# A change to a kernel

A Trainium2 kernel in Tile. Each change is traced through the code before it is run; then its result is given, and at the end why.

## The inputs

From the reference program:

~~~python
D_MODEL = 1024
BATCH = 1
SEQ = 2048
DEPTH = 1
CHUNK = 64
D_S5 = D_MODEL // 2
D_RWKV = D_MODEL - D_S5
S5_GROUP = 16
S5_GROUPS = D_S5 // S5_GROUP
S5_STATE = 64
RWKV_HEAD = 64
RWKV_HEADS = D_RWKV // RWKV_HEAD
W_RANK = 64
A_RANK = 64
G_RANK = 128
N_RW_COLS = 3 * D_RWKV + W_RANK + A_RANK + G_RANK
N_PROJ = D_S5 + N_RW_COLS
D_FF = 4 * D_MODEL
RMS_EPS = 1e-6
GN_EPS = 64e-5
DT_MIN = 1e-3
DT_MAX = 1e-1
kernel_name = "hymba_s5_rwkv7_sandwich_block"
_first_inputs = setup_inputs
_narrow_inputs = setup_inputs
~~~

The reference program's inputs, by name, type and shape:

~~~text
x: float32 [1, 2048, 1024]
g_pre_mix: float32 [1, 1024]
w_in: float32 [1, 1024, 2304]
s5_lam_re: float32 [1, 32, 64]
s5_lam_im: float32 [1, 32, 64]
s5_log_dt: float32 [1, 32]
s5_b_re: float32 [1, 32, 64, 16]
s5_b_im: float32 [1, 32, 64, 16]
s5_c_re: float32 [1, 32, 16, 64]
s5_c_im: float32 [1, 32, 16, 64]
s5_d: float32 [1, 512]
s5_w_glu: float32 [1, 512, 512]
s5_b_glu: float32 [1, 512]
rw_mu: float32 [1, 1792]
rw_w0: float32 [1, 512]
rw_w_up: float32 [1, 64, 512]
rw_a0: float32 [1, 512]
rw_a_up: float32 [1, 64, 512]
rw_g_up: float32 [1, 128, 512]
rw_k_k: float32 [1, 512]
rw_k_a: float32 [1, 512]
rw_r_k: float32 [1, 8, 64]
rw_gn_w: float32 [1, 512]
rw_gn_b: float32 [1, 512]
w_out: float32 [1, 1024, 1024]
g_post_mix: float32 [1, 1024]
g_pre_mlp: float32 [1, 1024]
w_ff_up: float32 [1, 1024, 4096]
w_ff_down: float32 [1, 4096, 1024]
g_post_mlp: float32 [1, 1024]
~~~

## The kernel

This version passes the check below. Parts that the changes do not touch are left out, as marked.

~~~python
import collections
import heapq
import math
from contextlib import ExitStack
import numpy as np
import concourse.bass as bass
import concourse.tile as tile
from concourse import mybir
F32 = mybir.dt.float32
F32R = mybir.dt.float32r
I32 = mybir.dt.int32
AF = mybir.ActivationFunctionType
ALU = mybir.AluOpType
AX = mybir.AxisListType
PSUM = bass.MemoryType.PSUM
DRAM = bass.MemoryType.DRAM
SEQ, DM, DFF = 2048, 1024, 4096
BLK = 512
NB = SEQ // BLK
HALF = 1024
C64 = 64
NH = 8
RMS_EPS, GN_EPS = 1e-6, 64e-5
E05 = math.exp(-0.5)
PCOL = {}
# ... lines 26 to 30 left out
NPAR = _o
EX_B, EX_RA, EX_RB = -6.610679816538895, 0.004348557921863183, 0.5657593955319018
EX_F, EX_G = -0.04339110492076334, 0.2880761163037704
KC = {"exb": EX_B, "exrb": EX_RB, "exg": EX_G, "one": 1.0}
KCOL = {n: i for i, n in enumerate(KC)}
KCOL["sgn"] = len(KC)
NK = len(KC) + 1
CO = {}
# ... lines 39 to 43 left out
NCON = _o
def constants():
    c = np.zeros((128, NCON), np.float32)
    p = np.arange(128)
    def put(n, v):
        o, w = CO[n]
        c[:, o:o + w] = v
    put("ident", np.eye(128))
    put("ones", 1.0)
    put("bd", (p[:, None] // 64) == (p[None] // 64))
    s = p[:, None] % 64
    t = np.arange(64)[None]
    put("mask", np.concatenate([s < t, s <= t], 1))
    d = np.zeros((8, 65))
    d[:, 0] = 1
    put("d1", d.reshape(1, 520))
    put("i0", np.eye(16).reshape(1, 256))
    kc = np.zeros((128, NK))
    for n, v in KC.items():
        kc[:, KCOL[n]] = v
    kc[:64, KCOL["sgn"]] = 1
    kc[64:, KCOL["sgn"]] = -1
    put("kc", kc)
    return c
MAGIC = 1.5 * 2.0 ** 23
LN2_HI, LN2_LO = 0.693145751953125, 1.4286068203094173e-06
PI2 = 6.28125, 0.0019350051879882812, 3.019916050561733e-07
P2H, P2L = 6.2831854820251465, -1.748455600074497e-07
class Engine:
    def __init__(self, chip, name, eng):
        self.chip, self.name, self.eng = chip, name, eng
    def __getattr__(self, op):
        def f(*args, **kw):
            outs, ins = [], []
            for i, v in enumerate(args):
                if isinstance(v, bass.AP):
                    (ins if i else outs).append(v)
            for k, v in kw.items():
                if isinstance(v, bass.AP):
                    (outs if k in ("out", "accum_out") else ins).append(v)
            if self.chip.peek is not None:
                self.chip.peek.append((self.name, outs, ins))
                return
            getattr(self.eng, op)(*args, **kw)
            self.chip.count(self.name, op, outs, ins, kw)
        return f
class Chip:
    def __init__(self, nc):
        self.nc, self.peek = nc, None
        self.free, self.ready, self.used = collections.defaultdict(float), {}, {}
        for n in ("tensor", "vector", "scalar", "gpsimd", "sync"):
            setattr(self, n, Engine(self, n, getattr(nc, n)))
        self.last, self.cols = 0.0, collections.defaultdict(float)
        self.log, self.label = [], None
    def price(self, e, op, outs, ins, kw):
        n = max(x.free_size() for x in outs[:1] + ins)
        psum = any(x.space == PSUM for x in ins)
        if e == "tensor":
            if op == "transpose":
                return 0.84 * outs[0].free_size()
            n = kw["rhs"].free_size()
            return 0.42 * n if kw["rhs"].dtype == F32R else 1.68 * max(n, kw["lhsT"].free_size())
        if e == "vector":
            if op == "reciprocal":
                return 70 + 6.25 * n
            two = psum or op not in ("tensor_scalar", "tensor_copy", "memset")
            return 66 + (1.04 if two else 0.53) * n
        if e == "scalar":
            return (50 if psum else 93) + 0.835 * n + 90 * isinstance(kw.get("bias", kw.get("scale")), bass.AP)
        if e == "gpsimd":
            return 150.0 * n if kw.get("op") == ALU.pow else 70 + 2.26 * n
        return 470
    TICK, WARM = 10240 / 3, 3060
    def warm(self, t):
        return self.cols[int(t / self.TICK) - 1] >= self.WARM
    def pe(self, t, d, op, outs, ins, kw):
        x = ins[0] if op == "transpose" else kw["rhs"]
        n = x.shape[0] / 128 * (x.free_size() if x.dtype == F32R else (2 if op == "transpose" else 4) * outs[0].free_size())
        rest = 1.0
        while True:
            k = int(t / self.TICK)
            f = d * (1 if self.cols[k - 1] >= self.WARM else 2)
            part = min(rest, max((k + 1) * self.TICK + 0.01 - t, 0.01) / f)
            self.cols[k] += n * part
            t += f * part
            rest -= part
            if rest <= 1e-9:
                return t
    DELAY = {"tensor": 250, "vector": 140, "scalar": 140, "gpsimd": 190, "sync": 150}
    def delay(self, e, w):
        if e == w:
            return 0 if e == "tensor" else 125
        return self.DELAY[e] + (90 if w == "tensor" else 0)
    def count(self, e, op, outs, ins, kw):
        t = self.free[e]
        for x in ins + outs:
            if x.name in self.ready:
                r, w = self.ready[x.name]
                if e != "sync" or w != "sync" or x in ins:
                    t = max(t, r + self.delay(e, w))
        for x in outs:
            if x.name in self.used:
                r, w = self.used[x.name]
                t = max(t, r if w == e else r + self.delay(e, w))
        d = self.price(e, op, outs, ins, kw)
        end = self.pe(t, d, op, outs, ins, kw) if e == "tensor" else t + d
        self.log.append((e, t, end, self.label, self.free[e], [x.name for x in ins]))
        self.free[e] = end
        if e == "sync":
            n = outs[0].nbytes
            end += 1700 + (n() if callable(n) else n) / 350
        for x in ins:
            if x.name not in self.used or self.used[x.name][0] < end:
                self.used[x.name] = (end, e)
        for x in outs:
            self.ready[x.name] = (max(end, self.ready.get(x.name, (0,))[0]), e)
        if e != "sync":
            self.last = max(self.last, end)
class K:
    def __init__(self, tc, a, out, dbg=None):
        self.tc, self.nc, self.a, self.out = tc, Chip(tc.nc), a, out
        self.dbg = dbg or {}
        self.ctx = ExitStack()
        self.eq, self.done, self.closed = [], {}, set()
        self.kept = [[self.w_loads(), 0.0, 5.3, None], [self.w_splits(), 0.0, 5.6, None]]
    def mark(self, label):
        self.nc.label = label
        if hasattr(self, "marks"):
            self.marks.append((label, int(self.tc.nc.cur_bb.bb.instructions[-1].name.split("-")[1])))
    def pool(self, name, bufs=1, space=None, ctx=None):
        kw = {} if space is None else {"space": space}
        return (ctx or self.ctx).enter_context(self.tc.tile_pool(name=name, bufs=bufs, **kw))
    def tt(self, *shape, ring="t"):
        pool, bufs, width, live = self.rings[ring]
        while True:
            busy = set()
            for e in self.eq:
                busy |= e[3] | e[4]
            for n in list(live):
                if n in self.closed and n not in busy:
                    live.discard(n)
            if len(live) < bufs:
                break
            yield "poll"
        x = pool.tile([128, width], F32, tag=ring, name=ring)
        live.add(x.name)
        n = 1
        for d in shape[1:]:
            n *= d
        x = x[0:shape[0], 0:n]
        if len(shape) == 3:
            x = x.rearrange("p (a b) -> p a b", b=shape[2])
        return x
    def close(self, *xs):
        for x in xs:
            self.closed.add(x.name)
    def t(self, pool, shape, tag, dt=F32, bufs=None):
        kw = {} if bufs is None else {"bufs": bufs}
        return pool.tile(list(shape), dt, tag=tag, name=tag, **kw)
    def setup(self):
        nc, a = self.nc, self.a
        self.cp = self.pool("const")
        self.wp = self.pool("w", 3)
        self.ap = self.pool("act", 8)
        self.dr = self.pool("dram", space=DRAM)
        con = self.t(self.cp, [128, NCON], "con")
        nc.sync.dma_start(out=con, in_=a["con"])
        self.con = lambda n: con[:, CO[n][0]:CO[n][0] + CO[n][1]]
        self.ident = self.con("ident")
        kc = self.con("kc")
        self.kc = lambda n: kc[:, KCOL[n]:KCOL[n] + 1]
        par = self.t(self.cp, [128, NPAR], "par")
        nc.sync.dma_start(out=par, in_=a["par"])
        self.par = lambda n, j=0: par[:, PCOL[n] + j:PCOL[n] + j + 1]
        self.parw = lambda n, w: par[:, PCOL[n]:PCOL[n] + w]
        d = self.t(self.cp, [128, 40], "der")
        self.der = {}
        o = 0
        for n, src, w, m, b in (("omu", "mu", 14, -1.0, 1.0), ("w0h", "w0", 4, 0.5, 0.0), ("a0h", "a0", 4, 0.5, 0.0),
                                ("kah", "ka", 4, 0.5, 0.0), ("ka1", "ka", 4, -0.5, 1.0), ("bgh", "bglu", 4, 0.5, 0.0)):
            nc.vector.tensor_scalar(out=d[:, o:o + w], in0=self.parw(src, w), scalar1=m, scalar2=b,
                                    op0=ALU.mult, op1=ALU.add)
            self.der[n] = d[:, o:o + w]
            o += w
        self.rstd2 = self.t(self.cp, [128, 16], "rstd2")
        self.hT = self.dbg.get("hT") or self.t(self.dr, [DM, SEQ], "hT")
        self.yT = self.dbg.get("yT") or self.t(self.dr, [512, SEQ], "yT")
        self.uT = self.t(self.dr, [512, 8, SEQ // 8], "uT")
        self.sT = self.dbg.get("sT") or self.t(self.dr, [512, 8, SEQ // 8], "sT")
        self.mixT = [self.t(self.dr, [DM, BLK], f"mixT{b}") for b in range(NB - 1)]
        self.pd = self.t(self.dr, [128, 16, 9, 32], "pd")
        self.tz = [self.t(self.dr, [2, 128, 128], f"tz{i}") for i in range(4)]
        self.s5m = self.t(self.dr, [16, 128, 4, 256], "s5m")
        self.s5c = self.t(self.dr, [16, 128, 2, 256], "s5c")
        self.s5k = self.t(self.cp, [128, 7, 32], "s5k")
        self.s5d = self.t(self.cp, [16, 32], "s5d")
        nc.sync.dma_start(out=self.s5d, in_=a["s5d"])
    def later(self, f, flag=None):
        nc = self.nc
        nc.peek = []
        f()
        ops, nc.peek = nc.peek, None
        ins, outs = ({x.name for o in ops for x in o[i]} for i in (2, 1))
        own = {x.name for x in ops[0][2]} | {x.name for x in ops[0][1]}
        self.eq.append((f, flag, ops[0][0], ins, outs, own))
    def need(self, *flags):
        for flag in flags:
            if flag not in self.done:
                yield flag
    def fire(self, *flags):
        for flag in flags:
            self.done[flag] = self.nc.last
    def bank(self, tag, shape=(128, BLK), flag=None):
        ring, pool, n = self.banks[tag]
        while len(ring) == n and ring[0] not in self.done:
            yield from self.need(ring[0])
        if len(ring) == n:
            ring.popleft()
        ring.append(flag)
        return self.t(pool, shape, tag)
    def elem(self):
        nc = self.nc
        best = None
        pi, po = set(), set()
        for i, (f, flag, e, ins, outs, own) in enumerate(self.eq):
            if i == self.look:
                break
            if not (ins & po or outs & pi or outs & po):
                t = nc.free[e]
                for x in own:
                    if x in nc.ready:
                        t = max(t, nc.ready[x][0] + nc.delay(e, nc.ready[x][1]))
                    if x in outs and x in nc.used and nc.used[x][1] != e:
                        t = max(t, nc.used[x][0] + nc.delay(e, nc.used[x][1]))
                if best is None or t < best[0]:
                    best = (t, i)
            pi |= ins
            po |= outs
        return best
    def merge(self, streams):
        nc = self.nc
        self.waits = []
        t0 = max(nc.free.values()) if self.kept else 0.0
        h = self.kept + [[g, t0, i, None] for i, g in enumerate(streams)]
        while any(x not in self.kept for x in h) or self.eq:
            r = [x for x in h if x[3] is None]
            x = min(r, key=lambda x: (x[1], x[2])) if r else None
            e = self.elem()
            if e and (x is None or e[0] <= x[1]):
                f, flag = self.eq[e[1]][:2]
                del self.eq[e[1]]
                self.mark("elem")
                nc.last = e[0]
# ... lines 297 to 301 left out
            else:
# ... lines 303 to 318 left out
                elif v == "vector":
                    x[1] = max(x[1], nc.free[v])
                elif isinstance(v, bass.AP):
                    x[1] = max(x[1], nc.ready[v.name][0])
                elif v not in self.done:
                    x[3] = v
                    x[1] = nc.last
            for y in h:
                if y[3] is not None and y[3] in self.done:
                    self.waits.append((y[0].__name__, y[3], y[1], max(y[1], self.done[y[3]] + 180)))
                    y[1] = max(y[1], self.done[y[3]] + 180)
                    y[3] = None
    def split(self, hi, lo, src, scale=None, eng=None):
        nc = self.nc
        if scale is None:
            nc.scalar.activation(out=hi, in_=src, func=AF.Copy)
            (eng or nc.vector).tensor_tensor(out=lo, in0=src, in1=hi.bitcast(F32), op=ALU.subtract)
        else:
            nc.scalar.activation(out=hi, in_=src, func=AF.Copy, scale=scale)
            nc.vector.scalar_tensor_tensor(out=lo, in0=src, scalar=scale, in1=hi.bitcast(F32),
                                           op0=ALU.mult, op1=ALU.subtract)
    def w_loads(self):
        for i, src in enumerate(self.wl):
            if i >= 3:
                yield from self.need(("ws", i - 3))
            raw = self.t(self.wp, [128, 4, 128], "raw")
            self.nc.sync.dma_start(out=raw, in_=src)
            self.wraw[i] = raw
            self.fire(("wd", i))
            yield
    def w_splits(self):
        for i in range(len(self.wl)):
            yield from self.need(("wd", i))
            if i >= 3:
                yield from self.need(("wu", i - 3))
            raw = self.wraw.pop(i)
            yield raw
            hi = self.t(self.wp, [128, 4, 128], "whi", F32R)
            lo = self.t(self.wp, [128, 4, 128], "wlo", F32R)
            v, g = self.nc.free["vector"], self.nc.free["gpsimd"]
            self.split(hi, lo, raw, eng=self.nc.vector if self.dyn and v < g + 300 else self.nc.gpsimd)
            self.whl[i] = (hi, lo)
            self.fire(("ws", i))
            yield
    def product(self, ps, act, nw, flag=None, first=None):
        nc = self.nc
        for i in range(nw):
            yield from self.need(("ws", self.wi))
            whi, wlo = self.whl.pop(self.wi)
            for k in range(4):
                if first is not None:
                    yield from self.need(first + (4 * i + k,))
                x = act[4 * i + k]
                f, l = i == 0 and k == 0, i == nw - 1 and k == 3
                nc.tensor.matmul(ps, lhsT=whi[:, k], rhs=x[0], start=f, stop=False)
                yield
# ... lines 375 to 383 left out
    def rstd(self, ss, out, n=DM, eps=RMS_EPS):
        nc = self.nc
        w = ss.shape[1]
        v = self.t(self.sm, [128, w], "rstd_v")
        nc.gpsimd.tensor_scalar(out=v, in0=ss, scalar1=1.0 / n, scalar2=eps, op0=ALU.mult, op1=ALU.add)
        nc.gpsimd.tensor_tensor(out=out, in0=v, in1=self.mhalf[:, 0:w], op=ALU.pow)
    def bcast(self, r4, flag):
        nc = self.nc
        ps = yield from self.bank("gr", flag=flag)
        for tt in range(4):
            dg = self.t(self.sm, [128, 128], "diag", bufs=2)
            nc.vector.tensor_scalar(out=dg, in0=self.ident, scalar1=r4[:, tt:tt + 1], scalar2=None, op0=ALU.mult)
            yield
            nc.tensor.matmul(ps[:, tt * 128:(tt + 1) * 128], lhsT=self.con("ones"), rhs=dg, start=True, stop=True)
        yield
        o = self.t(self.sm, [128, 512], "rbc")
        nc.scalar.copy(o, ps)
        self.fire(flag)
        return o
    def phase1(self, blocks=NB):
        nc, a = self.nc, self.a
        cx = ExitStack()
        with cx:
            self.sm = self.pool("small", 1, ctx=cx)
            self.ep = self.pool("elem", 1, ctx=cx)
            self.rings = {"t": (self.pool("tmp", 12, ctx=cx), 12, 520, set()), "s": (self.pool("s5", 7, ctx=cx), 7, 264, set())}
            self.up = self.pool("unit", 2, ctx=cx)
            self.pmm = self.pool("pmm", 2, PSUM, cx)
            self.pgr = self.pool("pgr", 2, PSUM, cx)
            self.puo = self.pool("puo", 1, PSUM, cx)
            self.ppo = self.pool("ppo", 1, PSUM, cx)
            self.pus = self.pool("pus", 2, PSUM, cx)
            p1 = self.p1 = self.pool("p1c", 1, ctx=cx)
            self.drb = self.pool("drb", 2, DRAM, cx)
            self.banks = {"mm": (collections.deque(), self.pmm, 2), "gr": (collections.deque(), self.pgr, 2)}
            self.look, self.dyn = 12, False
            self.mhalf = self.t(p1, [128, 8], "mhalf")
# ... lines 421 to 445 left out
            for x in self.ybd + [self.ebd, self.gbd, self.e16, self.g16, self.yc] + self.st:
                nc.gpsimd.memset(x, 0.0)
            two = lambda w, ms: [w[m][:, 4 * i:4 * i + 4] for m in ms for i in range(2)]
            self.wl = two(a["w_in"], order)
# ... lines 450 to 462 left out
            if "wn" in self.dbg:
                self.wl = self.wl[:2 * len(order)]
            self.wi, self.wraw, self.whl = 0, {}, {}
            self.units = [dict(b=b, j=j, s=4 * b + j) for b in range(blocks) for j in range(4)]
# ... lines 467 to 469 left out
    def chains(self):
        for u in self.units:
            yield from self.chain(u)
    def norms(self):
        for u in self.units:
            yield from self.gnorm(u)
    def inverses(self):
        for u in self.units:
            yield from self.inverse(u)
    def inputs(self):
        yield from self.first()
        for b in range(1, self.blocks):
            yield from self.need(("ta", 4 * b - 3))
            yield from self.norm(b)
            yield from self.act_split(b)
    def first(self):
        nc, a = self.nc, self.a
        xs = []
        for k in range(8):
            x = yield from self.tt(128, BLK)
            nc.sync.dma_start(out=x, in_=a["xT"][k * 128:(k + 1) * 128, 0:BLK])
            xs.append(x)
        ps = yield from self.bank("gr", (128, 4, 2), ("x0", 0))
        sq = []
        for k in range(8):
# ... lines 495 to 498 left out
            for i in range(4):
                nc.tensor.matmul(ps[:, i, :], lhsT=q[:, 128 * i:128 * i + 128], rhs=self.con("ones")[:, 0:2],
                                 start=k == 0 and i == 0, stop=k == 7, skip_group_check=True)
            self.close(q)
        r4 = self.t(self.sm, [128, 4], "rstdx")
# ... lines 504 to 511 left out
        for k in range(8):
# ... lines 513 to 515 left out
            lo = self.t(self.ap, [128, BLK], "alo", F32R)
            self.split(hi, lo, x, eng=nc.gpsimd if k % 2 else nc.vector)
            act.append((hi, lo))
            self.close(x)
            self.fire(("in", 0, k))
            yield "vector"
    def toks(self):
        for u in self.units:
            yield from self.tok_be(u)
    def preps(self):
        for u in self.units:
            yield from self.prep(u)
    def gramss(self):
        for u in self.units:
            yield from self.grams(u)
    def norm(self, b):
# ... lines 532 to 535 left out
        for q in range(10):
            if q < 8:
                xt = self.t(self.ep, [128, BLK], "xc_", bufs=2)
                r0 = t0 + (q // 2) * 128
                nc.sync.dma_start(out=xt, in_=a["x"][r0:r0 + 128, (q % 2) * 512:(q % 2) * 512 + 512])
# ... lines 541 to 552 left out
    def act_split(self, b):
# ... lines 554 to 557 left out
        def load(k):
            xs[k] = self.t(self.ep, [128, BLK], "xc_", bufs=2)
            nc.sync.dma_start(out=xs[k], in_=a["xT"][k * 128:(k + 1) * 128, t0:t0 + BLK])
        load(0)
        load(1)
        for k in range(8):
            yield from self.need(("act", b - 1, k))
            xc = xs.pop(k)
            yield xc
            nc.vector.scalar_tensor_tensor(out=xc, in0=xc, scalar=self.par("gpm", k), in1=self.rb[b],
                                           op0=ALU.mult, op1=ALU.mult)
            hi = self.t(self.ap, [128, BLK], "ahi", F32R)
            lo = self.t(self.ap, [128, BLK], "alo", F32R)
            self.split(hi, lo, xc, eng=nc.gpsimd if k % 2 else nc.vector)
            act.append((hi, lo))
            if k < 6:
                load(k + 2)
            self.fire(("in", b, k))
            yield "vector"
    def proj(self, flag, last=None, first=None):
        ps = yield from self.bank("mm", flag=flag)
        yield from self.product(ps, self.act, 2, last, first)
        return ps
    def shifted(self, ps, m, flag=None):
        nc = self.nc
# ... lines 583 to 586 left out
        def f1():
            nc.scalar.activation(out=t1, in_=ps, func=AF.Copy, scale=self.der["omu"][:, i:i + 1])
        def f2():
            nc.vector.scalar_tensor_tensor(out=o[:, 1:], in0=ps[:, :BLK - 1], scalar=mu, in1=t1[:, 1:],
                                           op0=ALU.mult, op1=ALU.add)
            nc.vector.scalar_tensor_tensor(out=o[:, 0:1], in0=self.carry[:, i:i + 1], scalar=mu, in1=t1[:, 0:1],
                                           op0=ALU.mult, op1=ALU.add)
            nc.vector.tensor_copy(self.carry[:, i:i + 1], ps[:, BLK - 1:BLK])
        self.later(f1)
        self.later(f2, flag)
        self.close(t1)
        return o
    def rank_up(self, n, p0, pn, x, j, ps):
        whi, wlo = self.lora[n]
        P = slice(p0, p0 + pn)
        for i, (w, y) in enumerate(((whi, x[0]), (wlo, x[0]), (whi, x[1]))):
            self.nc.tensor.matmul(ps, lhsT=w[P, j], rhs=y[P], start=i == 0, stop=i == 2)
    def block(self):
        nc, L = self.nc, self.later
# ... lines 606 to 620 left out
    def tok_be(self, u):
# ... lines 622 to 626 left out
        for q in range(2):
            bet.append(self.t(self.up, [128, 4, 128], "bet", bufs=4))
            ps = yield from self.bank("gr", (128, 4, 128), ("bet", u["s"], q))
            for i in range(4):
# ... lines 631 to 635 left out
    def prep(self, u):
        nc, L = self.nc, self.later
# ... lines 638 to 660 left out
        P = yield from self.tt(128, 8, 65)
        iP = yield from self.tt(128, 8, 64)
        pc = u["pc"] = self.t(up, [64, 2, 8], "pc", bufs=4)
        L(lambda: nc.scalar.activation(out=ta, in_=psa, func=AF.Tanh, scale=0.5, bias=self.der["a0h"][:, j:j + 1]), ("ta", s))
        L(lambda: nc.vector.scalar_tensor_tensor(out=w, in0=th, scalar=EX_F, in1=w, op0=ALU.mult, op1=ALU.add))
        self.close(th)
        L(lambda: (nc.gpsimd.memset(dec[:, :, 0:1], 0.0),
                   nc.scalar.activation(out=dec[:, :, 1:65], in_=ch(w), func=AF.Square, bias=self.kc("exg"))))
        self.close(w)
# ... lines 670 to 743 left out
        nc, L, up = self.nc, self.later, self.up
# ... lines 745 to 832 left out
        def fill16(q):
            for h in range(2):
                for bk in range(2):
                    o = 64 * h + 32 * bk
                    nc.scalar.copy(e16[o:o + 32, :, o + 16:o + 32],
                                   at[q][32 * bk:32 * bk + 32, h, :, 32 * bk + 16:32 * bk + 32])
        def fill32(q):
            for h in range(2):
                nc.scalar.copy(ebd[64 * h:64 * h + 32, :, 64 * h + 32:64 * h + 64], at[q][0:32, h, :, 32:64])
        def transpose():
            xc = self.t(ep, [128, 8, 32], "xc", bufs=2)
            nc.vector.transpose(out=xc.rearrange("p c t -> p (c t)"), in_=yc.rearrange("p c t -> p (c t)"))
            return xc
# ... lines 846 to 852 left out
        def first(q):
            for i in range(4):
                nc.tensor.matmul(po[:, 0, 4 * q + i, :], lhsT=e16[:, i, :], rhs=xc[:, 4 * q + i, 0:16], start=True, stop=True)
        def second(q):
            for i in range(4):
                nc.tensor.matmul(po[:, 1, 4 * q + i, :], lhsT=g16[:, i, :], rhs=yc[:, 4 * q + i, 16:32], start=True, stop=True)
        def move(q):
            for o in range(0, 128, 32):
                nc.scalar.copy(g16[o:o + 32, :, o:o + 16], po[o:o + 32, 0, 4 * q:4 * q + 4])
        def sub(q):
            y = yc[:, 4 * q:4 * q + 4, 16:32]
            nc.vector.tensor_tensor(out=y, in0=y, in1=po[:, 1, 4 * q:4 * q + 4], op=ALU.subtract)
# ... lines 865 to 990 left out
    def s5_params(self):
        nc, a, up = self.nc, self.a, self.up
        v, MUL, ADD, SUB = nc.vector, ALU.mult, ALU.add, ALU.subtract
        W = [self.t(up, [128, 2, 4, 128], "wr", bufs=4).rearrange("p h c t -> p (h c t)") for _ in range(4)]
        R = [m.rearrange("p a b -> p (a b)")[:, 512 * i:512 * i + 512] for m, _ in self.lanes for i in range(2)]
# ... lines 996 to 1002 left out
        def par(*gs):
            gs = list(gs)
            while gs:
                for g in list(gs):
                    try:
                        next(g)
                    except StopIteration:
                        gs.remove(g)
                yield
        def ts(out, x, s1, s2=None, op0=MUL, op1=ADD):
            v.tensor_scalar(out=out, in0=x, scalar1=s1, scalar2=s2, op0=op0, **({} if s2 is None else {"op1": op1}))
        def tt(out, x, y, op):
            v.tensor_tensor(out=out, in0=x, in1=y, op=op)
        def stt(out, x, s, y, op0, op1):
            v.scalar_tensor_tensor(out=out, in0=x, scalar=s, in1=y, op0=op0, op1=op1)
# ... lines 1018 to 1046 left out
        def magnitude():
            tt(x, lr, dt, MUL)
            yield
            yield from exp(mag, em1, x, 22)
# ... lines 1051 to 1126 left out
        def cmul(T, o, n, xr, xi, m):
            A, B = ([y[:, 0:32 * n].rearrange("p (g c) -> p g c", c=n) for y in m])
            b_ = lambda y: y.unsqueeze(2).to_broadcast([128, 32, n])
            (tr, ti) = T
            for out, op, y1, y2 in ((tr, SUB, xr, xi), (ti, ADD, xi, xr)):
                tt(A, tr[:, :, 0:n], b_(y1), MUL)
                tt(B, ti[:, :, 0:n], b_(y2), MUL)
                yield
                tt(out[:, :, o:o + n], A, B, op)
                yield
# ... lines 1137 to 1175 left out
        def powers():
            pf, pr = R[8], R[9]
            F, G = g16(pf), g16(pr)
# ... lines 1179 to 1183 left out
            for e in range(7):
                nc.scalar.copy(G[:, :, e::8], F[:, :, 6 - e::8])
            nc.gpsimd.memset(G[:, :, 7], 1.0)
            nc.gpsimd.memset(G[:, :, 15], 0.0)
            yield
            put(4, pf)
            put(5, pr)
        def rotations():
            tc_, tsn, E = W[1][:, 0:512], W[1][:, 512:1024], R[7]
            CT, ST, EV = g16(tc_), g16(tsn), g16(E)
            nc.gpsimd.memset(CT[:, :, 0], 1.0)
            nc.gpsimd.memset(ST[:, :, 0], 0.0)
            yield
            for i in range(4):
# ... lines 1198 to 1215 left out
            tt(k5[:, 0], m8, m8, MUL)
            nc.gpsimd.memset(EV[:, :, 8:12], 0.0)
            nc.gpsimd.memset(k5[:, 3:5], 0.0)
            yield
            put(8, E)
# ... lines 1221 to 1224 left out
    def s5_setup(self):
        nc = self.nc
        yield from self.need("s5p")
        for p in range(16):
            M = self.lanes[p % 2][0]
            wc, wd, VT, TP = (M[:, i] for i in range(4))
            prm = yield from self.tt(128, 192, ring="s")
            nc.sync.dma_start(out=prm.rearrange("p (e k) -> p e k", e=6), in_=self.pd[:, p, 0:6, :])
            B1, B1s, C1, C2, pf, pr = (prm[:, 32 * e:32 * e + 32].rearrange("p (g k) -> p g k", g=2) for e in range(6))
            yield prm
            V = yield from self.tt(128, 256, ring="s")
# ... lines 1236 to 1241 left out
            def outer(o, x1, y1, x2, y2, op):
                t = yield from self.tt(128, 256, ring="s")
                out, cb, jb = (cj, cb0, jb0) if o is V else (jc, cb1, jb1)
                nc.vector.tensor_tensor(out=out(o), in0=cb(x1), in1=jb(y1), op=ALU.mult)
                nc.gpsimd.tensor_tensor(out=out(t), in0=cb(x2), in1=jb(y2), op=ALU.mult)
                yield
                nc.gpsimd.tensor_tensor(out=o, in0=o, in1=t, op=op)
                self.close(t)
                yield
# ... lines 1251 to 1265 left out
            yield
            kp = yield from self.tt(16, 256, ring="s")
            K = kp.rearrange("p (g t c) -> p g t c", g=2, t=8)
            nc.scalar.copy(K[:, :, 1:8, :], ps[:, :, 1:8, :])
# ... lines 1270 to 1287 left out
    def s5_tables(self):
        nc = self.nc
        yield from self.need("s5p")
        for p in range(16):
            E = yield from self.tt(128, 2, 16, ring="s")
            nc.sync.dma_start(out=E, in_=self.pd[:, p, 8, :].rearrange("p (g k) -> p g k", g=2))
            t = self.lanes[p % 2][1]
            C, S = (t[:, i].rearrange("p (g w) -> p g w", g=2) for i in range(2))
# ... lines 1296 to 1298 left out
            for i in range(3):
                n = 16 << i
                q = yield from self.tt(128, 2, 128, ring="s")
                for g in range(2):
                    nc.scalar.activation(out=q[:, g, 0:n], in_=C[:, g, 0:n], func=AF.Copy, scale=E[:, g, 2 * i:2 * i + 1])
# ... lines 1304 to 1317 left out
    def s5_lane(self, lane):
# ... lines 1319 to 1345 left out
        else:
            yield from self.need(("bet", self.units[-1]["s"], 1))
            m = self.t(self.up, [128, 8, 2, 64], ("kr", "be")[lane - 2], bufs=1).rearrange("p c x t -> p (c x t)")
            m = m.rearrange("p (a b) -> p a b", a=4)
            t = self.t(self.ep, [128, BLK], "xc_", bufs=2).rearrange("p (a b) -> p a b", a=2)
        for p in range(lane, 16, 4):
            yield from self.s5_apply(1, p, m, t, "t")
    def s5_apply(self, hf, p, M, t, ring):
        nc, k5 = self.nc, self.s5k
        wc, wd, VT, TP = (M[:, i] for i in range(4))
        C, S = (t[:, i].rearrange("p (g w) -> p g w", g=2) for i in range(2))
# ... lines 1357 to 1360 left out
        U = yield from self.tt(128, 2, 128, ring=ring)
# ... lines 1362 to 1367 left out
        yield
        x = yield from self.tt(128, 2, 132, ring=ring)
        y = yield from self.tt(128, 2, 132, ring=ring)
        xi, yi = x[:, :, 1:129], y[:, :, 1:129]
        nc.scalar.copy(xi[0:64], ps[64:128])
# ... lines 1373 to 1375 left out
        yield
        nc.gpsimd.tensor_tensor(out=xi, in0=xi, in1=S, op=ALU.mult)
        yield
        nc.vector.tensor_tensor(out=yi, in0=yi, in1=xi, op=ALU.add)
# ... lines 1380 to 1385 left out
        if hf == 0:
            nc.gpsimd.tensor_copy(k5[:, 5, gs], yi[:, :, 127])
        nc.vector.tensor_tensor(out=xi, in0=yi, in1=C, op=ALU.mult)
        nc.scalar.copy(x[:, :, 0], k5[:, 3, gs])
# ... lines 1390 to 1410 left out
    def rwouts(self):
        nc = self.nc
        yield from self.need(*(("act", self.blocks - 1, k) for k in range(8)))
        A = [(self.t(self.ap, [128, BLK], "ahi", F32R), self.t(self.ap, [128, BLK], "alo", F32R)) for _ in range(4)]
        L = self.later
# ... lines 1416 to 1432 left out
    def phase2(self):
        nc = self.nc
        cx = ExitStack()
        with cx:
            self.sm = self.pool("small2", 2, ctx=cx)
            self.look, self.dyn = 40, True
            self.rings = {"t": (self.pool("tmp2", 66, ctx=cx), 66, 512, set())}
            pmm = self.pool("pmm2", 6, PSUM, cx)
            pgr = self.pool("pgr2", 2, PSUM, cx)
            self.banks = {"mm": (collections.deque(), pmm, 6), "gr": (collections.deque(), pgr, 2)}
            self.mhalf = self.t(self.sm, [128, 8], "mhalf", bufs=1)
            nc.vector.memset(self.mhalf, -0.5)
            self.yact, self.mix, self.mixs = ([[] for _ in range(NB)] for _ in range(3))
# ... lines 1446 to 1450 left out
    def hl(self):
        x = yield from self.tt(128, BLK)
        y = yield from self.tt(128, BLK)
        return x, y
    def zfirst(self):
        self.zact, self.z2 = ([[] for _ in range(NB)] for _ in range(2))
        yield from self.need(*(("act", self.blocks - 1, k) for k in range(8)))
        yield from self.need(("s5h", 0), ("s5h", 1))
        for k in range(4):
            hi, lo = (self.t(self.ap, [128, BLK], n, F32R) for n in ("ahi", "alo"))
            yield from self.zin(0, k, hi, lo)
    def s5in(self):
        for b in range(1, NB):
            if b >= 2:
                yield from self.need(("go", b - 2))
            for k in range(4):
                hi, lo = yield from self.hl()
                yield from self.zin(b, k, hi.bitcast(F32R), lo.bitcast(F32R))
    def zin(self, b, k, hi, lo):
        nc, L = self.nc, self.later
# ... lines 1471 to 1483 left out
        if b:
            self.z2[b].append(z)
        else:
            self.close(z)
        self.zact[b].append((hi, lo))
    def rwin(self):
        nc, L = self.nc, self.later
        for b in (NB - 1,):
            yield from self.need(("oo", b - 2))
            for k in range(4):
# ... lines 1494 to 1496 left out
                L(lambda y=y, hi=hi: nc.scalar.activation(out=hi.bitcast(F32R), in_=y, func=AF.Copy))
                L(lambda y=y, hi=hi, lo=lo: nc.gpsimd.tensor_tensor(out=lo.bitcast(F32R), in0=y, in1=hi, op=ALU.subtract),
                  ("rw", b, k))
                self.close(y)
                self.yact[b].append((hi, lo))
                yield
    def dense(self):
        yield from self.glu(0)
        for b in range(NB):
            if b + 1 < NB:
                yield from self.glu(b + 1)
            yield from self.wout(b)
        for hf in range(2):
            for fg in range(16):
                yield from self.ffup(hf, fg)
                if fg:
                    yield from self.ffdown(hf, fg - 1)
            yield from self.ffdown(hf, 15, ((0, 1),) if hf == 0 else ((0,), (1,)))
    def r(self, act):
        return [(x.bitcast(F32R), y.bitcast(F32R)) for x, y in act]
    def glu(self, b):
        nc, L = self.nc, self.later
        yield from self.need(("z", b, 0))
        z2 = self.z2[b]
        if b == 0:
            for hi, lo in self.zact[0]:
                z = yield from self.tt(128, BLK)
                L(lambda z=z, hi=hi, lo=lo: nc.gpsimd.tensor_tensor(out=z, in0=hi.bitcast(F32), in1=lo.bitcast(F32), op=ALU.add))
                z2.append(z)
        f = 1.0 if b else 2.0
        out = []
        for m in range(4):
# ... lines 1529 to 1544 left out
            self.close(th, z)
            out.append((hi, lo))
        if b == NB - 1:
            yield from self.need(("rw", b, 3))
        self.yact[b][0:0] = out
    def wout(self, b):
        nc, L = self.nc, self.later
        sq = yield from self.tt(128, BLK)
        ss = yield from self.tt(128, BLK)
        for m in range(8):
# ... lines 1555 to 1562 left out
            if m == 7:
                self.fire(("oo", b))
                for x in self.yact[b]:
                    self.close(*x)
            self.mix[b].append(mix)
            if b == NB - 1:
                L(lambda ps=ps, mix=mix: nc.scalar.copy(mix, ps), ("out", b, m))
            else:
                L(lambda ps=ps, mix=mix: nc.vector.tensor_tensor(out=mix, in0=mix, in1=ps, op=ALU.add), ("out", b, m))
            d = ss if m == 0 else sq
            L(lambda mix=mix, d=d: nc.scalar.activation(out=d, in_=mix, func=AF.Square), ("mix", b) if m == 0 else None)
            if m:
                L(lambda: nc.vector.tensor_tensor(out=ss, in0=ss, in1=sq, op=ALU.add), ("mix", b, 7) if m == 7 else None)
        self.close(sq)
        self.mixs[b] = ss
    def tsum(self, ss, flag, out):
        nc = self.nc
        ps = yield from self.bank("gr", (128, 4, 2), flag)
        for i in range(4):
            nc.tensor.matmul(ps[:, i, :], lhsT=ss[:, 128 * i:128 * i + 128], rhs=self.con("ones")[:, 0:2], start=True, stop=True)
        yield
        nc.vector.tensor_copy(out, ps[:, :, 0])
        self.fire(flag)
        yield
        self.rstd(out, out)
        yield
    def posts(self):
        nc, L = self.nc, self.later
        for b in range(NB):
            cols = slice(BLK * b, BLK * b + BLK)
            yield from self.need(("mix", b, 7))
            xs = []
            for m in range(8):
                x = yield from self.tt(128, BLK)
                nc.sync.dma_start(out=x, in_=self.a["xT"][128 * m:128 * m + 128, cols])
                xs.append(x)
            ss = self.mixs[b]
            yield 600.0
            r4 = self.t(self.sm, [128, 4], "r4")
            yield from self.tsum(ss, ("ms", b), r4)
            rb = yield from self.bcast(r4, ("mb", b))
            sq = yield from self.hl()
            for m in range(8):
                x, h, q = xs[m], self.mix[b][m], ss if m == 0 else sq[m % 2]
                L(lambda h=h, m=m, rb=rb: nc.vector.scalar_tensor_tensor(out=h, in0=h, scalar=self.par("gpost", m), in1=rb,
                                                                  op0=ALU.mult, op1=ALU.mult))
                L(lambda h=h, x=x: nc.vector.tensor_tensor(out=h, in0=h, in1=x, op=ALU.add))
                L(lambda h=h, m=m, cols=cols: nc.sync.dma_start(out=self.hT[128 * m:128 * m + 128, cols], in_=h))
                L(lambda h=h, q=q: nc.scalar.activation(out=q, in_=h, func=AF.Square))
                self.close(x, h)
                if m:
                    L(lambda q=q, ss=ss: nc.vector.tensor_tensor(out=ss, in0=ss, in1=q, op=ALU.add),
                      ("hsum", b) if m == 7 else None)
            yield from self.need(("hsum", b))
            yield 600.0
            yield from self.tsum(ss, ("hs", b), self.rstd2[:, 4 * b:4 * b + 4])
            self.close(ss, *sq)
            self.fire(("h", b))
    def hns(self):
        nc, L = self.nc, self.later
        for hf in range(2):
            for tb in range(2):
                b = 2 * hf + tb
                yield from self.need(("h", b))
                if hf:
                    yield from self.need(("up", 0, 15))
                rb = yield from self.bcast(self.rstd2[:, 4 * b:4 * b + 4], ("hb", b))
                for k in range(8):
                    x = yield from self.tt(128, BLK)
                    nc.sync.dma_start(out=x, in_=self.hT[128 * k:128 * k + 128, BLK * b:BLK * b + BLK])
                    if tb:
                        hi, lo = (y.bitcast(F32R) for y in (yield from self.hl()))
                    else:
                        hi, lo = (self.t(self.ap, [128, BLK], n, F32R) for n in ("ahi", "alo"))
                    L(lambda x=x, k=k, rb=rb: nc.vector.scalar_tensor_tensor(out=x, in0=x, scalar=self.par("gpmlp", k),
                                                                             in1=rb, op0=ALU.mult, op1=ALU.mult))
                    L(lambda x=x, hi=hi: nc.scalar.activation(out=hi, in_=x, func=AF.Copy))
                    L(lambda x=x, hi=hi, lo=lo: nc.vector.tensor_tensor(out=lo, in0=x, in1=hi.bitcast(F32), op=ALU.subtract),
                      ("hn", hf, tb, k))
                    self.close(x)
                    self.hact[hf][tb, k] = (hi, lo)
                    yield
    def mms(self, ps, w, x, first, last):
        nc = self.nc
        nc.tensor.matmul(ps, lhsT=w[0], rhs=x[0], start=first, stop=False)
        yield
        nc.tensor.matmul(ps, lhsT=w[0], rhs=x[1], start=False, stop=False)
        yield
        nc.tensor.matmul(ps, lhsT=w[1], rhs=x[0], start=False, stop=last)
        yield
    def weights(self):
        yield from self.need(("ws", self.wi))
        return self.whl.pop(self.wi)
    def wdone(self):
        self.fire(("wu", self.wi))
        self.wi += 1
    def ffup(self, hf, fg):
        nc, L = self.nc, self.later
        A = self.fa = getattr(self, "fa", {})
        for m in range(2):
            ps = []
            for tb in range(2):
                x = yield from self.bank("mm", flag=("up", hf, fg, m, tb))
                ps.append(x)
            for i in range(2):
                w = yield from self.weights()
                for tb in range(2):
                    for k in range(4):
                        kk = 4 * i + k
                        if fg == 0 and m == 0:
                            yield from self.need(("hn", hf, tb, kk))
                        yield from self.mms(ps[tb], (w[0][:, k], w[1][:, k]), self.hact[hf][tb, kk], kk == 0, kk == 7)
                self.wdone()
            for tb in range(2):
# ... lines 1677 to 1679 left out
                L(lambda r=r, p=ps[tb]: nc.scalar.activation(out=r, in_=p, func=AF.Relu), ("up", hf, fg, m, tb))
                L(lambda r=r, s=s: nc.gpsimd.tensor_tensor(out=s, in0=r, in1=r, op=ALU.mult))
                L(lambda r=r, hi=hi: nc.scalar.activation(out=hi.bitcast(F32R), in_=r, func=AF.Square))
                L(lambda s=s, hi=hi, lo=lo: nc.vector.tensor_tensor(out=lo.bitcast(F32R), in0=s, in1=hi, op=ALU.subtract),
# ... lines 1684 to 1692 left out
        nc, L = self.nc, self.later
# ... lines 1694 to 1705 left out
        nc, L = self.nc, self.later
# ... lines 1707 to 1730 left out
    def finals(self):
        nc, L = self.nc, self.later
        for hf in range(2):
            for tb in range(2):
                b = 2 * hf + tb
                cols = slice(BLK * b, BLK * b + BLK)
                yield from self.need(("up", hf, 15))
                xs = []
                for m in range(8):
                    x = yield from self.tt(128, BLK)
                    nc.sync.dma_start(out=x, in_=self.hT[128 * m:128 * m + 128, cols])
                    xs.append(x)
                yield from self.need(("fs", hf, tb))
                ss = self.fs[hf, tb]
                last = hf and tb
                if not last:
                    yield 600.0
# ... lines 1748 to 1751 left out
                for m in range(8):
                    x, y = xs[m], self.acc[hf][m, tb]
                    L(lambda y=y, m=m, rb=rb: nc.vector.scalar_tensor_tensor(out=y, in0=y, scalar=self.par("gpostm", m), in1=rb,
                                                                             op0=ALU.mult, op1=ALU.mult))
                    e = nc.gpsimd if m % 2 else nc.vector
                    L(lambda y=y, x=x, e=e: e.tensor_tensor(out=y, in0=y, in1=x, op=ALU.add))
                    L(lambda y=y, m=m, cols=cols: nc.sync.dma_start(out=self.out[128 * m:128 * m + 128, cols], in_=y))
                    self.close(x, y)
def layer(tc, args, out):
    k = K(tc, args, out)
    with k.ctx:
        k.setup()
        with tc.manual_schedule():
            k.phase1()
            k.phase2()
def host_inputs(I):
    I = {k: np.asarray(v) for k, v in I.items()}
# ... lines 1769 to 1773 left out
    def tiles(w, nk):
        n = w.shape[1] // 128
        return c(w.reshape(nk, 128, n, 128).transpose(2, 1, 0, 3))
    o["w_in"] = tiles(I["w_in"][0], 8)
    o["w_glu"] = tiles(I["s5_w_glu"][0], 4)
# ... lines 1779 to 1783 left out
    o["g_up"] = c(I["rw_g_up"][0])
    cols = lambda v: v.reshape(-1, 128).T
    names = {"gpm": "g_pre_mix", "mu": "rw_mu", "w0": "rw_w0", "a0": "rw_a0", "kk": "rw_k_k", "ka": "rw_k_a",
             "rk": "rw_r_k", "gnw": "rw_gn_w", "gnb": "rw_gn_b", "bglu": "s5_b_glu", "gpost": "g_post_mix",
             "gpmlp": "g_pre_mlp", "gpostm": "g_post_mlp"}
    o["par"] = c(np.concatenate([cols(I[names[n]][0].reshape(-1)) for n in PCOL], 1))
    two = lambda x, y: np.concatenate([x, y], 0)
    lam = [I["s5_lam_re"][0].T, I["s5_lam_im"][0].T, np.broadcast_to(I["s5_log_dt"][0], (64, 32))]
# ... lines 1792 to 1797 left out
    o["con"] = constants()
    return o
def kernel(**inputs):
    import concourse.bacc as _bacc
    import concourse.tile as _tile
    from concourse import mybir as _mybir
    from concourse.bass_utils import run_bass_kernel_spmd as _run
    nc = _bacc.Bacc("TRN2", target_bir_lowering=False, num_devices=1)
    arrays, args = {}, {}
    for name, a in host_inputs(inputs).items():
        arrays[f"in_{name}_dram"] = a
        args[name] = nc.dram_tensor(f"in_{name}_dram", a.shape, _mybir.dt.from_np(a.dtype), kind="ExternalInput").ap()
    out = nc.dram_tensor("out_0_dram", (DM, SEQ), F32, kind="ExternalOutput").ap()
    with _tile.TileContext(nc) as tc:
        layer(tc, args, out)
    r = _run(nc, [arrays], core_ids=[0])
    return np.ascontiguousarray(r.results[0]["out_0_dram"].T)[None]
~~~

## The check

Each version is built for the chip and then run in the instruction-level simulator with its race detector on. The run must end, and the outputs must be finite and agree with the reference within bounds. A version can fail by a data race, a semaphore race, a deadlock, NaN or inf, wrong values, a read of memory that it has not written, or a refusal by the build. The simulator fills memory that was never written with NaN and refuses most reads of bytes that still belong to an earlier tile. Tile gives a tile its slot at its first write; tiles of one tag take their slots in the order in which the code first writes them, while other ready work may be reordered; a deadlock over slots is found when the kernel is built. The race detector takes semaphore waits and drains, with what follows from them, as order. Queue order serves between TensorE's matmuls and transposes, except in the row-tile case below; on another engine it does not order a compute instruction's write after an earlier compute instruction's read, whatever the distance. It also counts as data races, when nothing orders them, two engines on one PSUM bank and 32-partition quadrant, reads included; two matmuls from different row tiles of one tiling mode into one bank and quadrant; and two Pool instructions in which different Q7 cores both read or both write the same 16 partitions, the cores being counted from each operand's start partition. A wait on an engine's compute instruction covers its earlier compute instructions. Most reads of SBUF or PSUM bytes last written under another tensor's name are refused, padding included.

## Change 1, to the kernel above

~~~diff
--- before.py
+++ after.py
@@ -93,6 +93,7 @@
         self.free, self.ready, self.used = collections.defaultdict(float), {}, {}
         for n in ("tensor", "vector", "scalar", "gpsimd", "sync"):
             setattr(self, n, Engine(self, n, getattr(nc, n)))
+        self.old, self.dma = {}, 0.0
         self.last, self.cols = 0.0, collections.defaultdict(float)
         self.log, self.label = [], None
     def price(self, e, op, outs, ins, kw):
@@ -129,11 +130,11 @@
             rest -= part
             if rest <= 1e-9:
                 return t
-    DELAY = {"tensor": 250, "vector": 140, "scalar": 140, "gpsimd": 190, "sync": 150}
+    DELAY = {"tensor": 250, "vector": 140, "scalar": 130, "gpsimd": 165, "sync": 150}
     def delay(self, e, w):
         if e == w:
             return 0 if e == "tensor" else 125
-        return self.DELAY[e] + (90 if w == "tensor" else 0)
+        return self.DELAY[e] + (60 if w == "tensor" else -60 if w == "gpsimd" and e != "sync" else 0)
     def count(self, e, op, outs, ins, kw):
         t = self.free[e]
         for x in ins + outs:
@@ -142,8 +143,8 @@
                 if e != "sync" or w != "sync" or x in ins:
                     t = max(t, r + self.delay(e, w))
         for x in outs:
-            if x.name in self.used:
-                r, w = self.used[x.name]
+            old = self.old.pop(x.name, None)
+            for r, w in (self.used.get(x.name, (0, e)), self.used.get(old, (0, e)), self.ready.get(old, (0, e))):
                 t = max(t, r if w == e else r + self.delay(e, w))
         d = self.price(e, op, outs, ins, kw)
         end = self.pe(t, d, op, outs, ins, kw) if e == "tensor" else t + d
@@ -151,7 +152,8 @@
         self.free[e] = end
         if e == "sync":
             n = outs[0].nbytes
-            end += 1700 + (n() if callable(n) else n) / 350
+            self.dma = max(self.dma, t + 1150) + (n() if callable(n) else n) / 357
+            end = self.dma + 780
         for x in ins:
             if x.name not in self.used or self.used[x.name][0] < end:
                 self.used[x.name] = (end, e)
@@ -164,7 +166,7 @@
         self.tc, self.nc, self.a, self.out = tc, Chip(tc.nc), a, out
         self.dbg = dbg or {}
         self.ctx = ExitStack()
-        self.eq, self.done, self.closed = [], {}, set()
+        self.eq, self.done, self.closed, self.slots = [], {}, set(), {}
         self.kept = [[self.w_loads(), 0.0, 5.3, None], [self.w_splits(), 0.0, 5.6, None]]
     def mark(self, label):
         self.nc.label = label
@@ -186,6 +188,7 @@
                 break
             yield "poll"
         x = pool.tile([128, width], F32, tag=ring, name=ring)
+        self.reuse(x, pool, ring, bufs)
         live.add(x.name)
         n = 1
         for d in shape[1:]:
@@ -199,7 +202,14 @@
             self.closed.add(x.name)
     def t(self, pool, shape, tag, dt=F32, bufs=None):
         kw = {} if bufs is None else {"bufs": bufs}
-        return pool.tile(list(shape), dt, tag=tag, name=tag, **kw)
+        x = pool.tile(list(shape), dt, tag=tag, name=tag, **kw)
+        self.reuse(x, pool, tag, bufs or pool.bufs)
+        return x
+    def reuse(self, x, pool, tag, n):
+        q = self.slots.setdefault((id(pool), tag), collections.deque())
+        if len(q) == n:
+            self.nc.old[x.name] = q.popleft()
+        q.append(x.name)
     def setup(self):
         nc, a = self.nc, self.a
         self.cp = self.pool("const")
~~~

### Trace

1. The diff, hunk by hunk.
 - `Chip.__init__` gains `self.old, self.dma = {}, 0.0`: two host-side values, no buffer.
 - `DELAY` alters scalar 140 to 130 and gpsimd 190 to 165; `delay` alters the tensor-producer term 90 to 60 and adds -60 for a gpsimd producer unless the consumer is sync.
 - `count` now also consults the last use and last write of the tile formerly in a slot, through `self.old.pop(x.name, None)`.
 - `count` prices a DMA through one shared clock `self.dma`.
 - `K.__init__` gains `self.slots`.
 - `tt` and `t` call the new `reuse`, which keeps a deque of names per `(id(pool), tag)`; `t` reads `pool.bufs`.
 - No tile shape, tag, bufs value, PSUM bank, semaphore or operand is edited.

2. Initialisation order. Does anything call `reuse` or `count` before the new fields exist? `Chip(tc.nc)` is built first and sets `old` and `dma` in its constructor. `K.__init__` then sets `slots`, and on the next line creates `self.w_loads()` and `self.w_splits()`. Those are generators, so their bodies do not run there. The first `self.t` is `con` in `setup`, after `__init__`. The fields are present.

3. `reuse` by hand. `pool("w", 3)` with tag `raw`: trips 0, 1, 2 append three names. Trip 3 sees `len(q) == 3`, pops the name of raw 0, and records `old[raw3] = raw0`. The length stays 3 to the last trip. For `bet` with `bufs=4`, `bufs or pool.bufs` gives 4. For `ring="t"` in phase 1, n is 12 and the first recorded predecessor is at the thirteenth tile. `tt` releases out of order, so the popped name may not be the tile really in that slot; the name goes only into a time estimate, so it misplaces no bytes.

4. Can a pool of phase 2 have the same `id` as a dead pool of phase 1? It would need an equal tag too. Then the deque could start filled, possibly longer than n, in which case `len(q) == n` is never true. The effect is a missing or stale `old` entry, again an estimate only. No exception follows.

5. `pool.bufs`. The pool comes from `enter_context(self.tc.tile_pool(name=name, bufs=bufs, **kw))`. The attribute is not shown on a printed line; the pool is made with a parameter of that name. A missing attribute would stop the build at the first `con`. This stays a small open risk and cannot be settled from the text.

6. Names. Does `x.name` identify one tile, although `name=tag`? `tt` does `live.add(x.name)` and tests `len(live) < bufs`, and `elem` looks for hazards by name; the kernel already depends on a distinct name per tile and on slices keeping it. The new dictionary `old` uses the same key.

7. `count` for the new loop. With x not in `used` and `old` None, the tuple is `(0, e)` three times, and `w == e` yields `max(t, 0)`, so t is unchanged. With x in `used`, the first entry reproduces the former statement exactly. With `old` set, `ready.get(old)` is a pair (time, engine), the right form to unpack. The pop occurs at the first counted write. In `later`, the peek branch returns before `count`, so peeking does not consume the entry.

8. `delay` values. The smallest are vector behind gpsimd, 140 - 60 = 80, and scalar behind gpsimd, 130 - 60 = 70. All are positive. For sync behind gpsimd it stays 150. `e == w` returns earlier. No clock goes backwards, and `pe` still gets finite times.

9. DMA clock. First DMA: `self.dma = max(0, 0 + 1150) + n/357`, `end = self.dma + 780`. A later one starts at the larger of the shared clock and t + 1150. `n` keeps the `callable` test of the old line. The value goes to `used` and `ready` only; `self.last` is still not moved by sync. No real wait is derived from it: Tile draws its dependencies from the accesses.

10. What can change on the machine? The estimates steer `merge`, `elem`, `yield raw`, `yield "vector"` and the choice in `w_splits`. So the emitted order of instructions changes, and with `self.dyn` some `lo` subtractions move between vector and gpsimd. Is each choice legal? The operands `raw`, `hi` and `lo` are all SBUF tiles from pool `w`; the Trainium skill forbids GpSimd only PSUM. Both arms are legal.

11. Can a new order break data flow? Queued operations pass one another only if `not (ins & po or outs & pi or outs & po)`, which keeps reads and writes of one name in order. A stream operation behind a queued one waits by flag: `need(("ws", ...))`, `need(("hsum", b))`, `need(("in", ...))` in `product`. These are logical, not timed. Tile then places semaphores for whatever order is emitted, so a data race does not follow.

12. Slots under a new order, weights. `w_loads` waits `("ws", i - 3)` before raw i; `w_splits` waits `("wu", i - 3)` before whi and wlo. With three slots these close by flag for trips 3, middle and last. The `tt` rings wait until a name is closed and absent from `busy`. The `mm` and `gr` banks wait on `ring[0]` in `done`. All independent of prices.

13. Slots without a flag: `rbc` in pool `small2`, two slots. `posts` reads `rb` in queued operations but waits `("hsum", b)`, which follows every `h` multiply. Within one `hf`, `hns` queues eight multiplies per block and goes on to the next `bcast` without a wait for them. Could a third `rbc` be written while a read of the first still sits in `eq`? `hns` takes x from a finite ring, and its next block needs `("h", b)`; `elem` emits the queue by readiness within 40 entries, and 24 entries per block fit in that window. Queued reads of `rbc` need only a loaded x. A large drift of the prices would be needed, while this edit moves delays by 10 to 85 ns and DMA ends by a queueing term. Not excluded by a flag, but not shown to happen.

14. `diag` has two slots and each is multiplied after one yield; two streams in `bcast` at once hold one each. `xc_` has two slots: `act_split` loads k + 2 only after the split of k is emitted. `norm`, `merge`, `chain` and `finals` are left out in part, so their slot margins cannot be traced.

15. Weighing. The edit refines a host-side time model; no operand, shape or tile count changes. The riskiest new access is the re-ordered first write of a tile in a reused slot, closed mostly by `need(("ws", i - 3))`, the `bank` ring and the `busy` test. The residual faults, in order, are a slot deadlock from a changed order (possible on some schedules) and the missing attribute of step 5. The forecast is a pass.

Verdict before the run: it passes the check (chance of passing: 80 in 100).

### Result

The version produced NaN or inf.

~~~text
NonfiniteError: hT_78 has 65536 nan elements, 100%
~~~

## Trying a fix

The message names `hT_78`, the DRAM tile `hT`. Its 65536 elements are 128 × 512, one load of `hns` or `finals`; 100% NaN fits a slice read before its store. `posts` queues the eight stores with `L` but no flag. `("hsum", b)` follows the last add, not the stores, so `("h", b)` can fire while stores are queued. `hns` then issues loads directly, past the queue's hazard test. In `elem`, `own` holds `hT`, so each store waits for the previous one's estimated end. That end now comes from `end = self.dma + 780`, over a shared DMA clock; this line likely moved a load ahead. Step 11 wrongly trusted the flags. `hns` needs a flag fired with the last store; stores leave in order. `finals` follows through `("up", hf, 15)`.

~~~diff
--- before.py
+++ after.py
@@ -1618,5 +1618,6 @@
                                                                   op0=ALU.mult, op1=ALU.mult))
                 L(lambda h=h, x=x: nc.vector.tensor_tensor(out=h, in0=h, in1=x, op=ALU.add))
-                L(lambda h=h, m=m, cols=cols: nc.sync.dma_start(out=self.hT[128 * m:128 * m + 128, cols], in_=h))
+                L(lambda h=h, m=m, cols=cols: nc.sync.dma_start(out=self.hT[128 * m:128 * m + 128, cols], in_=h),
+                  ("hw", b) if m == 7 else None)
                 L(lambda h=h, q=q: nc.scalar.activation(out=q, in_=h, func=AF.Square))
                 self.close(x, h)
@@ -1634,5 +1635,5 @@
             for tb in range(2):
                 b = 2 * hf + tb
-                yield from self.need(("h", b))
+                yield from self.need(("h", b), ("hw", b))
                 if hf:
                     yield from self.need(("up", 0, 15))
~~~

The eight stores share the output name `hT`, so the queue emits them in order and the flag of the last covers all. Every load of `hns` is then emitted after its store, and Tile orders the pair. The wait precedes `bcast`, so no `rbc` or ring tile is held during it. The remaining risk is another unflagged order in left-out lines, or the two `rbc` slots under the moved schedule. A pass is likelier than not. Chance of passing: 80 in 100.

The patched version passed the check.

The pass confirms that a flag on the last `hT` store of a block, waited for in `hns`, cures the fault; the patched version was not run on a chip. The flag orders more than needed: the first load waits for all eight stores to be emitted. "no `rbc` or ring tile is held" is true of that block only; `hact` can hold an earlier block's. For `finals`, the firing of `("up", hf, 15)` is a guess at left-out lines. That a queued operation fires its flag when it is emitted also rests on left-out lines of `merge`.

## Why change 1 failed

A flag orders emission only for the work that fires it and for what must be emitted before that work, and Tile takes its dependencies from the order in which accesses are emitted. The rule comes from the code and from the check's NaN fill. Before the change only the price order kept the stores ahead. By the code a chip would be harmed too: the load would fetch whatever the DRAM held (not run).

The trace in hindsight. Step 11 is false where it says "A stream operation behind a queued one waits by flag": it listed `need(("hsum", b))` without asking which queued operation that flag covers. Listing the queued writes in `posts` against the direct reads in `hns` would have shown the gap. Step 9 saw the DMA clock change but not that `elem` feeds it back through `nc.ready` of `hT`.

Step 13's "10 to 85 ns" is wrong: the largest change in a delay is 70 ns, for scalar behind gpsimd, because gpsimd behind gpsimd returns 125 earlier. Its "DMA ends by a queueing term" is incomplete: the fixed part of a DMA's estimate also falls, from 470 + 1700 = 2170 to 1150 + 780 = 1930. Step 15 misplaces "The riskiest new access": it was the direct load of `hT`, not a first write in a reused slot. The residual risks of step 15, a slot deadlock and a missing `pool.bufs`, did not stop the patched version.

To carry over. When a change alters the estimates that order emitted instructions, pair every direct access of a tensor with the queued accesses that it must follow, and check that a flag fired by the queued access itself, or by work that can be emitted only after it, stands before the direct one, or that the `merge` that queued it has ended, since its loop runs until `self.eq` is empty.
